# Start of the expert phase: four w1 units of expert 0 kept in freed buffers, expert 1 loaded earlier, raw ring order, bias row and semaphores rearranged

A Trainium2 kernel in raw Bass, reviewed for correctness before it was run.

## The reference

~~~python
import jax, jax.numpy as jnp
from jax import lax
import numpy as np
D_MODEL = 1024
BATCH = 1
SEQ = 512
DEPTH = 1
HEAD_DIM = 64
MIX_WIDTH = D_MODEL
RWKV_WIDTH = MIX_WIDTH // 2
FOX_WIDTH = MIX_WIDTH - RWKV_WIDTH
RWKV_HEADS = RWKV_WIDTH // HEAD_DIM
FOX_HEADS = FOX_WIDTH // HEAD_DIM
DECAY_LORA = 64
AAA_LORA = 64
GATE_LORA = 128
RWKV_IN = 3 * RWKV_WIDTH + DECAY_LORA + AAA_LORA + GATE_LORA
FOX_IN = 3 * FOX_WIDTH + FOX_HEADS
IN_WIDTH = RWKV_IN + FOX_IN
RWKV_SPLITS = [RWKV_WIDTH, 2 * RWKV_WIDTH, 3 * RWKV_WIDTH,
               3 * RWKV_WIDTH + DECAY_LORA, 3 * RWKV_WIDTH + DECAY_LORA + AAA_LORA]
FOX_SPLITS = [FOX_WIDTH, 2 * FOX_WIDTH, 3 * FOX_WIDTH]
Q_BLOCK = 128
N_EXPERTS = 32
TOP_K = 4
D_FF = D_MODEL
MOE_BLOCK = 128
SWIGLU_ALPHA = 1.702
SWIGLU_LIMIT = 7.0
RMS_EPS = 1e-5
RWKV_GN_EPS = 64e-5
kernel_name = "hymba_rwkv7_fox_moe_layer"
def rms_norm(x, g, eps=RMS_EPS):
    xf = x.astype(jnp.float32)
    y = xf * lax.rsqrt(jnp.mean(xf * xf, axis=-1, keepdims=True) + eps)
    return (y * g.astype(jnp.float32)).astype(x.dtype)
def rwkv7_group(u, mu, w0, w_up, a0, a_up, g_up, k_k, k_a, r_k, ln_w, ln_b):
    B, T, _ = u.shape
    H, N = RWKV_HEADS, HEAD_DIM
    u = u.astype(jnp.float32)
    u_prev = jnp.pad(u[:, :-1], ((0, 0), (1, 0), (0, 0)))
    u = u + (u_prev - u) * mu
    r, k, v, wl, al, gl = jnp.split(u, RWKV_SPLITS, axis=-1)
    w = -jax.nn.softplus(-(w0 + jnp.tanh(wl) @ w_up)) - 0.5
    decay = jnp.exp(-jnp.exp(w))
    a = jax.nn.sigmoid(a0 + al @ a_up)
    g = jax.nn.sigmoid(gl) @ g_up
    kk = (k * k_k).reshape(B, T, H, N)
    kk = kk / jnp.maximum(jnp.sqrt(jnp.sum(kk * kk, axis=-1, keepdims=True)), 1e-12)
    k = k * (1.0 + (a - 1.0) * k_a)
    r, k, v, decay, a = (t.reshape(B, T, H, N) for t in (r, k, v, decay, a))
    def step(S, inp):
        r_t, w_t, k_t, v_t, kk_t, a_t = inp
        s_kk = jnp.einsum('bhvk,bhk->bhv', S, kk_t)
        S = (S * w_t[:, :, None, :]
             - s_kk[..., None] * (kk_t * a_t)[:, :, None, :]
             + v_t[..., None] * k_t[:, :, None, :])
        return S, jnp.einsum('bhvk,bhk->bhv', S, r_t)
    S0 = jnp.zeros((B, H, N, N), jnp.float32)
    seq_inputs = tuple(jnp.moveaxis(t, 1, 0) for t in (r, decay, k, v, kk, a))
    _, y = lax.scan(step, S0, seq_inputs)
    y = jnp.moveaxis(y, 0, 1)
    mean = jnp.mean(y, axis=-1, keepdims=True)
    var = jnp.mean(jnp.square(y - mean), axis=-1, keepdims=True)
    y = ((y - mean) * lax.rsqrt(var + RWKV_GN_EPS)).reshape(B, T, RWKV_WIDTH) * ln_w + ln_b
    bonus = jnp.sum(r * k * r_k, axis=-1, keepdims=True) * v
    return (y + bonus.reshape(B, T, RWKV_WIDTH)) * g
def fox_group(u, f_bias, out_g):
    B, T, _ = u.shape
    H, Dh = FOX_HEADS, HEAD_DIM
    q, k, v, fl = jnp.split(u.astype(jnp.float32), FOX_SPLITS, axis=-1)
    q = q.reshape(B, T, H, Dh) * (Dh ** -0.5)
    k = k.reshape(B, T, H, Dh)
    v = v.reshape(B, T, H, Dh)
    log_f = jax.nn.log_sigmoid(fl + f_bias)
    c = jnp.transpose(jnp.cumsum(log_f, axis=1), (0, 2, 1))
    key_pos = jnp.arange(T)
    def query_block(i):
        start = i * Q_BLOCK
        qb = lax.dynamic_slice_in_dim(q, start, Q_BLOCK, axis=1)
        cb = lax.dynamic_slice_in_dim(c, start, Q_BLOCK, axis=2)
        s = jnp.einsum('bqhd,bkhd->bhqk', qb, k) + cb[..., :, None] - c[..., None, :]
        q_pos = start + jnp.arange(Q_BLOCK)
        s = jnp.where(key_pos[None, :] <= q_pos[:, None], s, -jnp.inf)
        p = jax.nn.softmax(s, axis=-1)
        return jnp.einsum('bhqk,bkhd->bqhd', p, v)
    o = lax.map(query_block, jnp.arange(T // Q_BLOCK))
    o = jnp.transpose(o, (1, 0, 2, 3, 4)).reshape(B, T, H, Dh)
    o = o * lax.rsqrt(jnp.mean(o * o, axis=-1, keepdims=True) + RMS_EPS)
    return o.reshape(B, T, FOX_WIDTH) * out_g
def clamped_swiglu(h):
    glu, lin = h[..., ::2], h[..., 1::2]
    glu = jnp.minimum(glu, SWIGLU_LIMIT)
    lin = jnp.clip(lin, -SWIGLU_LIMIT, SWIGLU_LIMIT)
    return glu * jax.nn.sigmoid(SWIGLU_ALPHA * glu) * (lin + 1.0)
def moe_ffn(h, router_w, router_b, w1, b1, w2, b2):
    B, T, D = h.shape
    n_tok = B * T
    n_slots = n_tok * TOP_K
    xt = h.reshape(n_tok, D)
    logits = (xt @ router_w + router_b).astype(jnp.float32)
    top_val, top_idx = lax.top_k(logits, TOP_K)
    gates = jax.nn.softmax(top_val, axis=-1)
    flat_e = top_idx.reshape(-1)
    order = jnp.argsort(flat_e)
    sorted_e = flat_e[order]
    sorted_tok = (order // TOP_K).astype(jnp.int32)
    sorted_gate = gates.reshape(-1)[order]
    sizes = jnp.bincount(flat_e, length=N_EXPERTS).astype(jnp.int32)
    padded = (sizes + MOE_BLOCK - 1) // MOE_BLOCK * MOE_BLOCK
    starts = jnp.cumsum(sizes) - sizes
    pad_ends = jnp.cumsum(padded)
    pad_starts = pad_ends - padded
    dest = pad_starts[sorted_e] + jnp.arange(n_slots, dtype=jnp.int32) - starts[sorted_e]
    n_pad = n_slots + N_EXPERTS * MOE_BLOCK
    n_blocks = n_pad // MOE_BLOCK
    slot_tok = jnp.zeros((n_pad,), jnp.int32).at[dest].set(sorted_tok)
    slot_gate = jnp.zeros((n_pad,), jnp.float32).at[dest].set(sorted_gate)
    block_start = jnp.arange(n_blocks, dtype=jnp.int32) * MOE_BLOCK
    block_e = jnp.minimum(jnp.searchsorted(pad_ends, block_start, side='right'), N_EXPERTS - 1)
    def expert_block(args):
        tok, gate, e = args
        hid = xt[tok] @ w1[e] + b1[e]
        out = clamped_swiglu(hid) @ w2[e] + b2[e]
        return out * gate[:, None].astype(out.dtype)
    outs = lax.map(expert_block, (slot_tok.reshape(n_blocks, MOE_BLOCK),
                                  slot_gate.reshape(n_blocks, MOE_BLOCK), block_e))
    y = jnp.zeros((n_tok, D), outs.dtype).at[slot_tok].add(outs.reshape(n_pad, D))
    return y.reshape(B, T, D).astype(h.dtype)
def setup_inputs(seed: int = 0) -> dict:
    key = jax.random.key(seed)
    ks = jax.random.split(key, 25)
    L = DEPTH
    f32 = jnp.float32
    def nrm(k, shape, scale):
        return scale * jax.random.normal(k, shape, f32)
    return {
        "x": jax.random.normal(ks[0], (BATCH, SEQ, D_MODEL), f32),
        "attn_norm_g": 1.0 + nrm(ks[1], (L, D_MODEL), 0.02),
        "w_in": nrm(ks[2], (L, D_MODEL, IN_WIDTH), D_MODEL ** -0.5),
        "rwkv_mu": jax.random.uniform(ks[3], (L, RWKV_IN), f32),
        "rwkv_w0": jax.random.uniform(ks[4], (L, RWKV_WIDTH), f32, -6.0, -0.5),
        "rwkv_w_up": nrm(ks[5], (L, DECAY_LORA, RWKV_WIDTH), 0.5 * DECAY_LORA ** -0.5),
        "rwkv_a0": nrm(ks[6], (L, RWKV_WIDTH), 0.5),
        "rwkv_a_up": nrm(ks[7], (L, AAA_LORA, RWKV_WIDTH), AAA_LORA ** -0.5),
        "rwkv_g_up": nrm(ks[8], (L, GATE_LORA, RWKV_WIDTH), GATE_LORA ** -0.5),
        "rwkv_k_k": 0.85 + nrm(ks[9], (L, RWKV_WIDTH), 0.02),
        "rwkv_k_a": 1.0 + nrm(ks[10], (L, RWKV_WIDTH), 0.02),
        "rwkv_r_k": nrm(ks[11], (L, RWKV_HEADS, HEAD_DIM), 0.1),
        "rwkv_ln_w": 1.0 + nrm(ks[12], (L, RWKV_WIDTH), 0.02),
        "rwkv_ln_b": nrm(ks[13], (L, RWKV_WIDTH), 0.01),
        "fox_f_bias": jax.random.uniform(ks[14], (L, FOX_HEADS), f32, 1.0, 4.0),
        "fox_out_g": 1.0 + nrm(ks[15], (L, FOX_WIDTH), 0.02),
        "w_out": nrm(ks[16], (L, MIX_WIDTH, D_MODEL), MIX_WIDTH ** -0.5),
        "ffn_norm_g": 1.0 + nrm(ks[17], (L, D_MODEL), 0.02),
        "router_w": nrm(ks[18], (L, D_MODEL, N_EXPERTS), D_MODEL ** -0.5),
        "router_b": nrm(ks[19], (L, N_EXPERTS), 0.01),
        "expert_w1": nrm(ks[20], (L, N_EXPERTS, D_MODEL, 2 * D_FF), D_MODEL ** -0.5),
        "expert_b1": nrm(ks[21], (L, N_EXPERTS, 2 * D_FF), 0.01),
        "expert_w2": nrm(ks[22], (L, N_EXPERTS, D_FF, D_MODEL), D_FF ** -0.5),
        "expert_b2": nrm(ks[23], (L, N_EXPERTS, D_MODEL), 0.01),
        "final_norm_g": 1.0 + nrm(ks[24], (D_MODEL,), 0.02),
    }
def reference(x, attn_norm_g, w_in, rwkv_mu, rwkv_w0, rwkv_w_up, rwkv_a0, rwkv_a_up,
              rwkv_g_up, rwkv_k_k, rwkv_k_a, rwkv_r_k, rwkv_ln_w, rwkv_ln_b,
              fox_f_bias, fox_out_g, w_out, ffn_norm_g, router_w, router_b,
              expert_w1, expert_b1, expert_w2, expert_b2, final_norm_g):
    for l in range(DEPTH):
        h = rms_norm(x, attn_norm_g[l])
        u = h @ w_in[l]
        y_rwkv = rwkv7_group(u[..., :RWKV_IN], rwkv_mu[l], rwkv_w0[l], rwkv_w_up[l],
                             rwkv_a0[l], rwkv_a_up[l], rwkv_g_up[l], rwkv_k_k[l],
                             rwkv_k_a[l], rwkv_r_k[l], rwkv_ln_w[l], rwkv_ln_b[l])
        y_fox = fox_group(u[..., RWKV_IN:], fox_f_bias[l], fox_out_g[l])
        mix = jnp.concatenate([y_rwkv.astype(x.dtype), y_fox.astype(x.dtype)], axis=-1)
        x = x + mix @ w_out[l]
        x = x + moe_ffn(rms_norm(x, ffn_norm_g[l]), router_w[l], router_b[l],
                        expert_w1[l], expert_b1[l], expert_w2[l], expert_b2[l])
    return rms_norm(x, final_norm_g)
_drawn_inputs = setup_inputs
def setup_inputs(seed=0):
    import zlib
    import numpy as np
    out = dict(_drawn_inputs(seed))
    spreads = {}
    factors = {'rwkv_w_up': 2.772,
     'rwkv_k_k': 3.683,
     'rwkv_ln_w': 3.328,
     'rwkv_ln_b': 6.506,
     'expert_b1': 8.0,
     'expert_b2': 8.0,
     'final_norm_g': 2.852}
    for name, (base, spread) in spreads.items():
        noise = np.random.default_rng([zlib.crc32(name.encode()), seed]).standard_normal(out[name].shape)
        drawn = base * np.exp(spread * noise) if base else spread * noise
        out[name] = __import__('jax').numpy.asarray(drawn.astype(out[name].dtype))
    for name, factor in factors.items():
        out[name] = (out[name] * factor).astype(out[name].dtype)
    return out
~~~

## The kernel before

This version passed the check below.

Parts that the change does not touch are left out, as marked.

~~~python
import concourse.bass as bass
from concourse import mybir
from contextlib import ExitStack
import math
def hymba_layer(nc, x, attn_norm_g, w_in, mu, w0, w_up, a0, a_up, g_up, k_k, k_a, r_k, ln_w, ln_b,
                f_bias, out_g, w_out, ffn_norm_g, router_w, router_b, w1, b1, w2, b2, final_norm_g, out):
    f32 = mybir.dt.float32
    f32r = mybir.dt.float32r
    bf16 = mybir.dt.bfloat16
    i32 = mybir.dt.int32
    u32 = mybir.dt.uint32
    ALU = mybir.AluOpType
    ACT = mybir.ActivationFunctionType
    AX = mybir.AxisListType.X
    P = 128
    T, D = x.shape[1], x.shape[2]
    TT, KT = T // P, D // P
    H, N = r_k.shape[1], r_k.shape[2]
    HW = H * N
    JT = HW // P
    LORA = w_up.shape[1]
    C = P
    NC = T // C
    MID = C // 2
    FOX0 = 3 * HW + 2 * LORA + g_up.shape[1]
    E, F2 = router_w.shape[2], w1.shape[3]
    FT = F2 // 2 // P
    TOPK = 4
    NS = 96
    EXTRA = -(-T // NS) - 1
    NOVF = 22
    assert NOVF >= T * TOPK // NS and NOVF % 2 == 0
    NB = E + NOVF
    CH = 6
    CW = 512
    CB = 32
    NG = NS // CB
    HC = CW // 2
    assert F2 == 4 * CW and NG * CB == NS
    W1U, W2U = KT, FT // 2
    UNITS = W1U + W2U
    FIRST = UNITS - W1U
    RAW = UNITS
    GLU_TOP = 7.0 / (1.0 + math.exp(-1.702 * 7.0))
    NPOS = NS * (EXTRA + 1)
    SPREAD = 16
    AT_E = (E - 1) % SPREAD * (NS // SPREAD) + (E - 1) // SPREAD
    assert NOVF + 2 <= E - 4
    KAPPA = 0.6065306597126334
    LEVELS = 7
    LOW = 4
    DB = 1 << LOW
    ND = C // DB
    RMS_EPS, GN_EPS = 1e-5, 64e-5
    SPARE = P
    slot_tokens = nc.dram_tensor("slot_tokens", [NPOS * E, 2], i32).ap()
    diag_in = nc.dram_tensor("diag_in", [JT, ND, 2 * NC, DB, DB], f32).ap()
    diag_out = nc.dram_tensor("diag_out", [2, ND, NC * H // 2, DB, DB], f32).ap()
    h2_rows = nc.dram_tensor("h2_rows", [T + SPARE, D], f32).ap()
    x_sum = nc.dram_tensor("x_sum", [T + SPARE, D], f32).ap()
    ctx = ExitStack()
    with ctx:
        end_of = {}
        def sb(name, shape, dt=f32):
            tensor = ctx.enter_context(nc.sbuf_tensor(name, shape, dt))
# ... lines 66 to 69 left out
        def sem(name):
            return ctx.enter_context(nc.semaphore(name))
        slots = sb("slots", [P, CH, KT, CW])
        xs = sb("xs", [P, TT, D])
        hT = sb("hT", [P, KT, T])
        AR = sb("AR", [P, JT, NC, 2 * C])
        BK = sb("BK", [P, JT, NC, 2 * C])
        qk = sb("qk", [P, 2, JT, T])
        shiftbuf = sb("shiftbuf", [P, 2, T + 1])
        def region(t2d, off, size):
            return t2d[:, off:off + size]
        slot_flat = [slots[:, s].rearrange("p k f -> p (k f)") for s in range(CH)]
        S4 = KT * CW
        decay_s, decay_c = (slot_flat[3].rearrange("p (j a t) -> p a j t", a=2, j=JT)[:, a] for a in range(2))
        vT = region(slot_flat[4], 0, JT * T).rearrange("p (j t) -> p j t", j=JT)
        aT = region(slot_flat[4], JT * T, JT * T).rearrange("p (j t) -> p j t", j=JT)
        G = region(slot_flat[5], 0, TT * HW).rearrange("p (t c) -> p t c", t=TT)
# ... lines 87 to 96 left out
        w_in_raw = [region(slot_flat[0], n * 2 * D, 2 * D).rearrange("p (k f) -> p k f", k=KT) for n in range(2)]
        u_hi, u_lo = ([rounded(f"u_{nm}{n}", "slots", CH * S4, S4 + (2 * o + n) * D, [P, KT, P]) for n in range(2)]
                      for o, nm in enumerate(("hi", "lo")))
        fqk = xs[:, :, :].rearrange("p t d -> p (t d)").rearrange("p (a j t) -> p a j t", a=2, j=JT)
# ... lines 101 to 108 left out
        HB = C // 2
        UP, DOWN = slice(0, HB), slice(HB, C)
# ... lines 111 to 113 left out
        CT = region(slot_flat[4], JT * T, 2 * H * C).rearrange("p (q h t) -> p q h t", q=2, h=H)
        XT = region(slot_flat[2], 0, NC * H * C).rearrange("p (f q h t) -> p q f h t", f=2, q=NC, h=H // 2)
# ... lines 116 to 120 left out
        Lf, CTf, XTf = region(s3, 0, 2 * H * C), region(slot_flat[4], JT * T, 2 * H * C), slot_flat[2]
        def per_chunk(usual, last):
            return [usual] * (NC - 1) + [last]
        KAR = per_chunk(*(region(m, 0, H * 2 * C).rearrange("p (h t) -> p h t", h=H) for m in (qkf, CTf)))
        BR = per_chunk(*(region(m, o, H * C).rearrange("p (h t) -> p h t", h=H) for m, o in ((qkf, 2 * H * C), (Lf, 0))))
        MV = per_chunk(region(qkf, 3 * H * C + HW, HW), region(Lf, H * C + HW, HW))
# ... lines 127 to 130 left out
        U = per_chunk(region(fv2, TT * HW + 2 * HW, HW), region(XTf, HW, HW))
        sbf = shiftbuf[:, :, :].rearrange("p b t -> p (b t)")
        V = [region(sbf, HW, HW), region(sbf, 0, HW)]
# ... lines 134 to 136 left out
        ST = region(s3, 2 * H * C + 2 * HW, JT * P).rearrange("p (j v) -> p j v", j=JT)
        STc = region(s3, 2 * H * C + 3 * HW, JT * N).rearrange("p (j v) -> p j v", j=JT)
        STt = region(s3, 2 * H * C + 3 * HW + JT * N, JT * N).rearrange("p (j v) -> p j v", j=JT)
        ARf = AR[:, :, :, :].rearrange("p j c t -> p (j c t)")
        BKf = BK[:, :, :, :].rearrange("p j c t -> p (j c t)")
        hTf = hT[:, :, :].rearrange("p k t -> p (k t)")
        hrow = region(BKf, 0, 2 * D).rearrange("p (b d) -> p b d", b=2)
        h2row = region(qkf, 0, TT * D).rearrange("p (t d) -> p t d", t=TT)
        junk = region(ARf, 0, D)
        g1row = region(ARf, D, D)[0:1]
        ones_row = region(ARf, 2 * D, P)[0:1]
        busy = region(ARf, 3 * D, P)
        squares = region(BKf, 2 * D, D)
        xg = region(slot_flat[0], 0, 2 * D).rearrange("p (b d) -> p b d", b=2)
        last_junk = region(slot_flat[0], 0, D)
        def gated(ap):
            return ap.rearrange("p (g f) -> p g f", g=NG)
        act, glu_t = (gated(region(slot_flat[0], n * D, NG * HC)) for n in (2, 3))
        lin_t = gated(region(sbf, 0, NG * HC))
        g2row = region(BKf, 3 * D, D)
        sig = gated(region(BKf, 0, NG * HC))
        inner = gated(region(qk[:, :, :, :].rearrange("p a j t -> p (a j t)"), 0, NG * CW))
        qkx = qk[:, :, :, :].rearrange("p a j t -> p (a j t)")
        bias_row = region(qkx, NG * CW, CW)
        bias_raw = [region(qkx, (NG + 1 + n) * CW, CW)[0:P:CB] for n in range(2)]
        bias_of = [region(qkx, (NG + 1 + n) * CW, CW) for n in range(2)]
        xT = [region(BKf, 3 * CW + n * KT * P, KT * NS).rearrange("p (k s) -> p k s", s=NS) for n in range(2)]
        BW = JT * NC * 2 * C
        actT = [region(m, 3 * D, KT * NS).rearrange("p (k s) -> p k s", s=NS) for m in (qkx, hTf)]
        def halves_of(t):
            return t.rearrange("p (b k) s -> p b k s", b=2)
        pair_of = [ARf.rearrange("p (k f) -> p k f", k=KT)] + [slots[:, r] for r in (1, 4, 5, 2, 3)]
        raw = [pair_of[r // 2][:, r % 2 * 4:r % 2 * 4 + 4, :] for r in range(RAW)]
        onehot = region(BKf, 0, TT * TOPK * E).rearrange("p (t k e) -> p t k e", t=TT, e=E)
        slotk = region(BKf, CW, TT * TOPK * E).rearrange("p (t k e) -> p t k e", t=TT, e=E)
        gatesT = rounded("gatesT", "BK", BW, 2 * CW, [3 * E, T])
        sum_back = [region(slot_flat[4], n * D, D) for n in range(TT)]
        slot0, slot1 = (region(sbf, n * TT * NS, TT * NS).rearrange("p (t s) -> p t s", t=TT) for n in range(2))
        ob = region(hTf, 0, 2 * D).rearrange("p (b d) -> p b d", b=2)
        gfin = region(hTf, 2048, D)
        outb = [region(hTf, 3072, D), region(hTf, 0, D), region(hTf, D, D), region(slot_flat[0], D, D)]
        gates_at = region(sbf, NG * HC, NG * 2 * E).rearrange("p (g e) -> p g e", g=NG)
        VR = {}
        vrow = 0
        for nm, src in (("g1", attn_norm_g), ("mu", mu), ("w0", w0), ("a0", a0), ("kk", k_k), ("ka", k_a),
                        ("rk", r_k), ("og", out_g), ("g2", ffn_norm_g)):
            n = 1
            for d in src.shape:
                n *= d
# ... lines 186 to 194 left out
        lnb = sb("lnb", [P, HW])
        b2r = [rounded(f"b2r_{nm}", nm, HW, 0, [3 * E, CW]) for nm in ("lnw", "lnb")]
        rw = sb("rw", [P, KT, E])
        rb = sb("rb", [P, E])
# ... lines 199 to 202 left out
        OFF = (TT - 1) * P
# ... lines 204 to 206 left out
        DW = 2 * DB * DB
        dblock = stepm[:, 0:DW].rearrange("p (f r c) -> p f r c", f=2, c=DB)
        dprod = stepm[:, OFF + 2 * P:OFF + 4 * P].rearrange("p (f x) -> p f x", f=2)
        dinv = levmask[:, 0:LOW, :].rearrange("p l c -> p (l c)").rearrange("p (f r c) -> p f r c", f=2, c=DB)
        y_part = [m[0:2 * CB] for m in (lnw[:, :], lnb[:, :], stepm[:, 0:CW])]
        b2_half = [stepm[0:3 * E, 0:CW], levmask[:, :, :].rearrange("p l c -> p (l c)")[0:3 * E, 0:CW]]
        identb = sb("identb", [P, P], bf16)
        causal = sb("causal", [P, P], bf16)
# ... lines 215 to 238 left out
        tokid = sb("tokid", [P, TT], i32)
        lg = sb("lg", [P, TT, E])
        m8 = sb("m8", [P, TT, 8])
        i8 = sb("i8", [P, TT, 8], u32)
# ... lines 243 to 277 left out
        banks = ctx.enter_context(nc.psum_tensor("banks", [P, 8, 512], f32))
        bank = [banks[:, b, :] for b in range(8)]
        hid = banks[:, 2:2 + NG, :]
        table_bank = 0
        HID, Y0 = 2, 2 + NG
        g1_banks = banks[:, 6:8, :].rearrange("p b f -> p (b f)")
        b2_banks = banks[:, 6:8, :]
# ... lines 285 to 372 left out
        xg_loaded = [sem(f"xg_loaded{q}") for q in range(2)]
        raw_loaded = [sem(f"raw_loaded{r}") for r in range(RAW)]
        g2_in = sem("g2_in")
        bias_raised = sem("bias_raised")
        unit_used = sem("unit_used")
        xt_full = sem("xt_full")
        x_ready = sem("x_ready")
        first_half_turned = sem("first_half_turned")
        hid_free = sem("hid_free")
        sig_ready = sem("sig_ready")
        gate_parts_ready = sem("gate_parts_ready")
        act_ready = sem("act_ready")
        a_ready = sem("a_ready")
        x_turned = sem("x_turned")
        bias_spread = sem("bias_spread")
        y_part_ready = sem("y_part_ready")
        gates_spread = sem("gates_spread")
        store_done = [sem(f"store_done{q}") for q in range(2)]
        gfin_in = sem("gfin_in")
        normed = sem("normed")
        out_ready = sem("out_ready")
        out_stored = [sem(f"out_stored{t}") for t in range(TT)]
        plan, uses = {}, [0] * 8
        def put(name, b):
            plan[name] = (b, uses[b])
            uses[b] += 1
        U_ORDER = [12, 13, 14, 15, 0, 1, 2, 3, 4, 5, 6, 7, 8, 9, 10, 11, 16, 17, 18, 19, 20, 21, 22, 23, 24, 25]
        L_BEHIND = [19, 21, 23, 24]
        for tt in range(TT):
            for half in range(2):
                put(("hT", tt, half), 2 * tt + half)
        put(("vec",), 7)
        nrot = 0
        def rot(name):
            nonlocal nrot
            put(name, nrot % 8)
            nrot += 1
# ... lines 410 to 432 left out
        FOX_STEPS = len(units) + 2
        FOX_ALONE = 4
# ... lines 435 to 448 left out
        def between(a, b):
            st, taken = [], 0
            for n, stage in enumerate(a):
                st.append(stage)
                while taken * len(a) < (n + 1) * len(b) and taken < len(b):
                    st.append(b[taken])
                    taken += 1
# ... lines 456 to 473 left out
        rwkv_stages += [("MV", 3), ("o", 0, 0), ("U", 3), ("Yfrom", 3), ("o", 0, 1), ("yT", 2), ("Y", 3),
                        ("o", 1, 0), ("h2T", 0, 0), ("h2T", 0, 1), ("o", 1, 1), ("lg", 0), ("yT", 3),
                        ("pos", 0), ("o", 2, 0), ("h2T", 1, 0), ("h2T", 1, 1), ("o", 2, 1), ("lg", 1),
                        ("h2T", 2, 0), ("h2T", 2, 1), ("pos", 1), ("o", 3, 0), ("lg", 2), ("h2T", 3, 0),
                        ("pos", 2), ("o", 3, 1), ("x0", 0), ("h2T", 3, 1), ("lg", 3), ("x0", 1),
                        ("pos", 3), ("x0", 2), ("index1", 0), ("x0", 3)]
        def turned_in(tt):
# ... lines 481 to 485 left out
        for st in rwkv_stages:
# ... lines 487 to 490 left out
            elif kind == "foxT":
                if 1 <= tt <= len(units):
                    put(("PT", *units[tt - 1]), 2)
            elif kind in ("X0", "P", "X", "XT") and tt < 2:
                put(st, 4 + 2 * tt + nth_of[tt] % 2)
                nth_of[tt] += 1
# ... lines 497 to 505 left out
            elif kind in ("U", "state", "yT"):
                put(st, 6)
            elif kind in ("vt", "bt", "kt", "KAR", "BR", "MV") and tt < 3:
                put(st, 4 + nth_of["p"] % (4 if tt == 0 and kind in ("KAR", "BR") else 2))
                nth_of["p"] += 1
            elif kind not in ("Y", "x0", "frms", "fscale"):
                put(st, nth_of["r"] % 6)
                nth_of["r"] += 1
        def filled(eng, *name):
            b, n = plan[name]
            eng.wait_ge(bank_full[b], n + 1)
        def emptied(eng, *name):
            b, n = plan[name]
            eng.wait_ge(bank_free[b], n + 1)
        def free_of(name):
            return bank_free[plan[name][0]]
        def wait_loaded(eng, i, n):
            eng.wait_ge(raw_loaded[n % RAW], i * (2 * UNITS // RAW * 16) + (n // RAW + 1) * 16)
        def wait_used(eng, i, n):
            eng.wait_ge(unit_used, i * (2 * UNITS) + (n + 1 + RAW))
        block = ctx.enter_context(nc.Block())
        W1_T = w1[0].rearrange("e (k p) f -> p e k f", p=P)
        W2_T = w2[0].rearrange("e (p j h) f -> p e j (h f)", p=P, h=2)
        def load_w1(eng, e, k, n):
            eng.dma_start(raw[n % RAW].rearrange("p (k c) f -> p k (c f)", k=1),
                          W1_T[:, bass.ds(e, 1), k:k + 1, :].rearrange("p a k f -> p (a k) f"))\
               .then_inc(raw_loaded[n % RAW], 16)
        def load_w2(eng, e, j, n):
            eng.dma_start(raw[n % RAW].rearrange("p (k c) f -> p k (c f)", k=1),
                          W2_T[:, bass.ds(e, 1), j:j + 1, :].rearrange("p a k f -> p (a k) f"))\
               .then_inc(raw_loaded[n % RAW], 16)
        def load_bias(eng, e, q):
            eng.dma_start(bias_raw[q], b1[0, bass.ds(e, 1), :].rearrange("a (j f) -> (a j) f", j=4)).then_inc(bias_loaded[q], 16)
        @block.sync
        def _(sp):
            sp.dma_start(xs[:, 0, :], x[0, 0:P, :]).then_inc(x_in[0], 16)
            sp.dma_start(g1row, attn_norm_g).then_inc(g1_in, 16)
            for tt in range(1, TT):
                sp.dma_start(xs[:, tt, :], x[0, tt * P:(tt + 1) * P, :]).then_inc(x_in[tt], 16)
            w_in_v = w_in[0].rearrange("(k p) f -> p k f", p=P)
            def load_w_in(n):
                o = U_ORDER[2 * n] * P
                sp.dma_start(w_in_raw[n % 2], w_in_v[:, :, o:o + 2 * P]).then_inc(w_in_loaded[n % 2], 16)
# ... lines 549 to 597 left out
            for half in range(2):
                if half == 0:
                    filled(sp, "S", *units[-1])
                    for tt in range(TT):
                        sp.dma_start(xs[:, tt, :], x[0, tt * P:(tt + 1) * P, :]).then_inc(x_in[tt], 16)
                    filled(sp, "foT", TT - 1)
                else:
                    filled(sp, "XT", TT - 1, LEVELS - 1, 1)
                sp.dma_start(slots[:, half], w_out_v[:, :, half * CW:(half + 1) * CW]).then_inc(w_out_loaded[half], 16)
            filled(sp, "Y", TT - 1)
            sp.dma_start(g2row, ffn_norm_g.to_broadcast([P, D])).then_inc(g2_in, 16)
            for g in range(2):
                for n in range(3):
                    sp.dma_start(b2_half[g][n * E:(n + 1) * E], b2[0, :, g * CW:(g + 1) * CW]).then_inc(b2_in, 16)
            filled(sp, "yT", TT - 1)
            emptied(sp, "Y", TT - 1)
            for r in range(FIRST):
                sp.sem_inc(raw_loaded[r], 16)
            for k in range(W1U):
                load_w1(sp, 0, k, FIRST + k)
            for u in (0, 1):
                load_w1(sp, 1, u, UNITS + u)
            for tt in range(TT):
                for half in range(2):
                    emptied(sp, "o", tt, half)
                if tt < TT - 1:
                    sp.wait_ge(hrow_ready, TT + tt + 1)
                else:
                    for u in (2, 3):
                        load_w1(sp, 1, u, UNITS + u)
                    sp.wait_ge(rows_scaled, 1)
                sp.dma_start(h2_rows[tt * P:(tt + 1) * P, :], h2row[:, tt, :]).then_inc(h2_stored[tt], 16)
            for tt in range(TT):
                sp.wait_ge(h2_stored[tt], 16)
            sp.wait_ge(xt_full, 2)
            for q in range(2):
                load_bias(sp, q, q)
            def next_units(i, q, e, e_before, begun=0):
                for u in range(begun, UNITS):
                    n = q * UNITS + u
                    wait_used(sp, i, n - RAW)
                    if u == 2:
                        load_bias(sp, e, q)
                    if u < W1U:
                        load_w1(sp, e, u, n)
                    else:
                        load_w2(sp, e_before, u - W1U, n)
            next_units(0, 1, 1, 0, FIRST)
            with sp.Fori(1, E // 2) as i:
                for q in range(2):
                    next_units(i, q, i * 2 + q, i * 2 + (q - 1))
            for j in range(W2U):
                wait_used(sp, E // 2, j - RAW)
                load_w2(sp, E - 1, j, j)
            sp.wait_ge(tables_ready, 1)
            npairs = sp.value_load(pairs_i[0:1, 0:1], min_val=E // 2, max_val=NB // 2)
            with sp.Fori(E // 2, NB // 2) as i:
                with sp.If(i < npairs):
                    for q in range(2):
                        e = sp.value_load(blkexp[0:1, bass.ds(i * 2 + (q - E), 1)], min_val=0, max_val=E - 1)
                        for u in range(UNITS):
                            n = W2U + q * UNITS + u
                            wait_used(sp, i, n - RAW)
                            if u == 2:
                                load_bias(sp, e, q)
                            if u < W1U:
                                load_w1(sp, e, u, n)
                            else:
                                load_w2(sp, e, u - W1U, n)
            for q in range(2):
                sp.wait_ge(store_done[q], npairs * 16 + 16)
            for tt in range(TT):
                sp.dma_start(sum_back[tt], x_sum[tt * P:(tt + 1) * P, :]).then_inc(sum_in[tt], 16)
            for tt in range(TT):
                sp.wait_ge(out_ready, tt + 1)
                sp.dma_start(out[0, tt * P:(tt + 1) * P, :], outb[tt]).then_inc(out_stored[tt], 16)
            for tt in range(TT):
                sp.wait_ge(out_stored[tt], 16)
        @block.gpsimd
        def _(pool):
            steps = [0]
            def step(ins):
                steps[0] += 1
                ins.then_inc(pool_step, 1)
                pool.wait_ge(pool_step, steps[0])
            def select(dst, pattern, op, fill, base, cm):
                step(nc.gpsimd.affine_select(out=dst, in_=dst, compare_op=op, fill=fill, base=base,
                                             pattern=pattern, channel_multiplier=cm))
            step(nc.gpsimd.memset(busy, 0.0))
            step(nc.gpsimd.memset(eps[:, 0:1], RMS_EPS))
            step(nc.gpsimd.memset(eps[:, 1:2], GN_EPS))
            step(nc.gpsimd.memset(ones_row, 1.0))
            step(nc.gpsimd.memset(ident[:, :], 0.0))
# ... lines 691 to 794 left out
            for st in rwkv_stages:
                kind, tt = st[0], st[1]
                if kind == "X0" or kind == "P" and st[2] < LEVELS - 1:
                    lv, hf = LOW if kind == "X0" else st[2] + 1, st[-1]
                    if lv == LOW:
# ... lines 800 to 804 left out
                    nc.gpsimd.tensor_tensor(CT[:, tt % 2, 4 * hf:4 * hf + 4].rearrange("p (j g) t -> p j g t", g=2), L_halves[hf][:, tt],
                                            levmask[:, lv, :].unsqueeze(1).unsqueeze(1).to_broadcast([C, 2, 2, C]), ALU.mult)\
                        .then_inc(ct_ready, 1)
                if kind == "fox" and 7 <= tt < 7 + DB // 2:
                    if tt == 7:
                        pool.wait_ge(diag_read[1], 16)
                    for s in range(DB - 1 - 2 * (tt - 7), max(DB - 3 - 2 * (tt - 7), 0), -1):
                        substitute(1, s)
                if kind == "yT" and tt >= 2:
                    scale_y(tt)
                if st in (("KAR", 1, 0, 0), ("KAR", 2, 0, 0)):
# ... lines 816 to 836 left out
            pool.wait_ge(idx_in, 16)
            def gather(b, q, last_row=T, first=False):
                if not first:
                    pool.wait_ge(x_turned, b - 2)
# ... lines 841 to 844 left out
                pool.indirect_dma_start(xg[0:NS, q, :], None, h2_rows,
                                        bass.IndirectOffsetOnAxis(ap=idx[:, q:q + 1], axis=0),
                                        bounds_check=last_row, oob_is_err=False)\
                    .then_inc(xg_loaded[q], 16)
            def add_rows(i, q, b):
# ... lines 850 to 854 left out
                pool.indirect_dma_start(x_sum, bass.IndirectOffsetOnAxis(ap=idy[:, q:q + 1], axis=0),
                                        ob[0:NS, q, :], None, compute_op=ALU.add,
                                        bounds_check=T, oob_is_err=False).then_inc(store_done[q], 16)
            pool.sem_inc(idy_copied, 1)
            gather(2, 0, T + SPARE - 1, True)
# ... lines 860 to 898 left out
        def _(act):
# ... lines 900 to 1100 left out
            def x_copy_first():
                act.wait_ge(first_half_turned, 1)
                nc.scalar.copy(halves_of(xT[0])[:, 0], first_turned[:, 0]).then_inc(x_ready, 1)
                act.wait_ge(xt_full, 2)
                nc.scalar.copy(halves_of(xT[0])[:, 1], first_turned[:, 1]).then_inc(x_ready, 1)
            def move_part(b, i, n_after, first_bank=Y0):
                act.wait_ge(y_scaled, b + 1)
# ... lines 1108 to 1147 left out
        def _(pe):
# ... lines 1149 to 1155 left out
            pe.sem_inc(unit_used, RAW + FIRST)
            def keep_busy(b, count):
                for _ in range(count):
                    nc.tensor.matmul(bank[b][:, 0:P], busy[:, :], busy[:, :], start=True, stop=True)
# ... lines 1160 to 1314 left out
            def positions(tt):
# ... lines 1316 to 1320 left out
                if tt == TT - 1:
                    for t2 in range(TT):
                        ins = nc.tensor.matmul(ps[:, E:2 * E], ones_b[:, :], Msel[:, t2, :], start=False, stop=(t2 == TT - 1),
                                               skip_group_check=True)
                end(ins, "pos", tt)
            def first_tokens(tt):
# ... lines 1327 to 1335 left out
                for k in range(KT):
                    ins = nc.tensor.matmul(bank[6 + k // 4][:, (k % 4) * NS:(k % 4 + 1) * NS], h2row[:, tt, k * P:(k + 1) * P],
                                           slot0[:, tt, :], start=(tt == 0 and k % 4 == 0), stop=(tt == TT - 1),
                                           skip_group_check=True)
                    if tt == TT - 1 and k == KT // 2 - 1:
                        ins.then_inc(first_half_turned, 1)
                if tt == TT - 1:
# ... lines 1343 to 1349 left out
            for st in rwkv_stages:
# ... lines 1351 to 1426 left out
                elif kind == "MV":
# ... lines 1428 to 1430 left out
                    for h in range(H):
                        nc.tensor.matmul(ps[:, h * N:(h + 1) * N], KAR[tt][:, h, 0:C], V[q][:, h * N:(h + 1) * N],
                                         start=(h == 0), stop=False, skip_group_check=True)
                    pe.wait_ge(state_ready, tt + 1)
                    for j in range(JT):
                        ins = nc.tensor.matmul(ps[:, j * P:(j + 1) * P], AR[:, j, tt, 0:C], ST[:, j, :],
                                               start=False, stop=True, skip_group_check=True)
                    end(ins, *st)
                elif kind == "U":
# ... lines 1440 to 1447 left out
                elif kind == "Yfrom":
                    ps = begin("Y", tt)
                    for j in range(JT):
                        nc.tensor.matmul(ps[:, j * P:(j + 1) * P], AR[:, j, tt, C:2 * C], ST[:, j, :],
                                         start=(j == 0), stop=False, skip_group_check=True)
                    for h in range(H):
                        nc.tensor.matmul(ps[:, h * N:(h + 1) * N], KAR[tt][:, h, C:2 * C], V[q][:, h * N:(h + 1) * N],
                                         start=False, stop=False, skip_group_check=True)
                elif kind == "state":
                    ps = begin(*st)
# ... lines 1458 to 1460 left out
                    for h, j, lo in heads:
                        hv = slice(h * N, (h + 1) * N)
                        nc.tensor.matmul(ps[lo:lo + N, j * N:(j + 1) * N], Ktok[tt][:, hv], V[q][:, hv], start=True, stop=False)
                        ins = nc.tensor.matmul(ps[lo:lo + N, j * N:(j + 1) * N], Btok[tt][:, hv], U[tt][:, hv], start=False, stop=True)
                    end(ins, *st)
                elif kind == "Y":
                    emptied(pe, "U", tt)
                    pe.wait_ge(scores_masked, 6 * tt + 6)
                    for h in range(H):
                        hv = slice(h * N, (h + 1) * N)
                        ins = nc.tensor.matmul(bank[7][:, hv], BR[tt][:, h, :], U[tt][:, hv], start=False, stop=True,
                                               skip_group_check=True)
                    end(ins, *st)
# ... lines 1474 to 1479 left out
                elif kind == "o":
# ... lines 1481 to 1487 left out
                    for k in range(KT):
                        if k == 6 and inside(tt, st[2]) is not None:
                            positions(inside(tt, st[2]))
                        ins = nc.tensor.matmul(ps[:, :], hT[:, k, tt * P:(tt + 1) * P], slots[:, st[2], k, :],
                                               start=(k == 0), stop=(k == KT - 1))
                    end(ins, *st)
# ... lines 1494 to 1504 left out
                elif kind == "h2T":
# ... lines 1506 to 1510 left out
                    end(ins, *st)
                elif kind == "lg":
                    pe.wait_ge(rw_ready, 1)
                    emptied(pe, "h2T", tt, 0)
# ... lines 1515 to 1523 left out
            def gate_transposes():
                pe.wait_ge(gates_set, TT)
                for tt in range(TT):
                    ins = nc.tensor.transpose(bank[6][0:3 * E, tt * P:(tt + 1) * P],
                                              all_gates[:, tt].rearrange("p n e -> p (n e)"), ident[:, :])
                ins.then_inc(gT_full, 1)
            def b2_product(tt):
                if tt == 0:
                    pe.wait_ge(gatesT_split, 2)
                else:
                    pe.wait_ge(b2_taken, tt)
                for half in range(2):
                    ins = nc.tensor.matmul(bank[6 + half][:, :], gatesT[:, tt * P:(tt + 1) * P],
                                           b2r[half][:, :], start=True, stop=True)
                ins.then_inc(b2_full, 1)
            def w1_unit(i, n, k, q):
                wait_loaded(pe, i, n)
                for g in range(NG):
                    for j in range(4):
                        ins = nc.tensor.matmul(bank[HID + g][j * CB:(j + 1) * CB, :], xT[q][:, k, g * CB:(g + 1) * CB],
                                               raw[n % RAW][:, j, :], start=(k == 0), stop=(k == KT - 1))
                ins.then_inc(unit_used, 1)
            def w2_unit(i, n, j, q, first_bank=Y0):
                wait_loaded(pe, i, n)
                for g in range(NG):
                    for c in range(4):
                        ins = nc.tensor.matmul(bank[first_bank + g][c * CB:(c + 1) * CB, :],
                                               actT[q][:, 2 * j + c // 2, g * CB:(g + 1) * CB],
                                               raw[n % RAW][:, c, :], start=(j == 0), stop=(j == W2U - 1))
                ins.then_inc(unit_used, 1)
            def w2_block(i, q):
                pe.wait_ge(a_ready, i * 2 + q)
                for j in range(W2U):
                    w2_unit(i, q * UNITS + W1U + j, j, 1 - q)
            def block_work(i, q, overflow=False):
                b = i * 2 + q
                pe.wait_ge(hid_free, b)
                pe.wait_ge(x_turned, b)
                for k in range(W1U):
                    w1_unit(i, q * UNITS + k, k, q)
                    if k == 2 and overflow:
                        overflow_rows()
                pe.wait_ge(y_scaled, b)
                w2_block(i, q)
            pe.wait_ge(x_ready, 1)
            for k in range(W1U):
                if k == 4:
                    pe.wait_ge(x_ready, 2)
                w1_unit(0, FIRST + k, k, 0)
            def first_block():
                gate_transposes()
                pe.wait_ge(hid_free, 1)
                pe.wait_ge(x_turned, 1)
                for k in range(W1U):
                    w1_unit(0, UNITS + k, k, 1)
                    if k in (3, 4, 5, 6):
                        b2_product(k - 3)
                pe.wait_ge(b2_taken, TT)
                w2_block(0, 1)
            def overflow_rows():
                pe.wait_ge(ovf_diag_ready, 1)
                nc.tensor.matmul(bank[table_bank][:, 0:2 * E], ones_b[0:E, :], ovf_diag[:, :, :].rearrange("p n e -> p (n e)"),
                                 start=True, stop=True).then_inc(ovf_full, 1)
            first_block()
            for q in range(2):
# ... lines 1589 to 1595 left out
            for j in range(W2U):
                w2_unit(E // 2, j, j, 1, HID)
            pe.wait_ge(y_scaled, E + 1)
            pe.wait_ge(tables_ready, 1)
            npairs = pe.value_load(pairs_i[0:1, 0:1], min_val=E // 2, max_val=NB // 2)
            with pe.Fori(E // 2, NB // 2) as i:
                with pe.If(i < npairs):
                    for q in range(2):
                        b, n = i * 2 + q, W2U + q * UNITS
                        pe.wait_ge(hid_free, b)
                        pe.wait_ge(x_turned, b)
                        for k in range(W1U):
                            w1_unit(i, n + k, k, q)
                        pe.wait_ge(a_ready, b + 1)
                        pe.wait_ge(y_scaled, b + 1)
                        for j in range(W2U):
                            w2_unit(i, n + W1U + j, j, q)
        @block.vector
        def _(dve):
# ... lines 1615 to 1736 left out
            for j in range(JT):
                A_, R_, B_, K_ = AR[:, j, :, 0:C], AR[:, j, :, C:2 * C], BK[:, j, :, 0:C], BK[:, j, :, C:2 * C]
# ... lines 1739 to 1782 left out
            def fox_step(i):
                if i < len(units) and i % 2 == 0:
                    for n in (i, i + 1):
                        filled(dve, "S", *units[n])
# ... lines 1787 to 1969 left out
            def spread_bias(i, b, q):
                dve.wait_ge(bias_loaded[q], i * 16 + 16)
                dve.sem_inc(waited, 1)
                nc.vector.stream_shuffle(bias_row, bias_of[q], [0] * CB).then_inc(bias_spread, 1)
                dve.wait_ge(bias_spread, b + 1)
                tensor_scalar(bias_row[:, 1:CW:2], bias_row[:, 1:CW:2], 1.0, None, ALU.add).then_inc(bias_raised, 1)
            def add_parts(b, q, stores, first_bank=Y0):
                dve.wait_ge(store_done[q], stores * 16)
                for g in range(NG):
                    dve.wait_ge(y_part_ready, b * NG + (g + 1))
                    for half in range(2):
                        at = slice(half * CB, (half + 1) * CB)
# ... lines 1982 to 1985 left out
            def spread_gates(cols):
# ... lines 1987 to 1989 left out
                ins.then_inc(gates_spread, 1)
            def swiglu(i, b, n, first=False):
                wait_used(dve, i, n)
                dve.wait_ge(bias_raised, b + 1)
                tensor_tensor(inner, hid, bias_row.unsqueeze(1).to_broadcast([P, NG, CW]), ALU.add).then_inc(hid_free, 1)
                if not first:
                    dve.wait_ge(a_ready, b)
# ... lines 1997 to 2001 left out
                nc.vector.scalar_tensor_tensor(act, glu_t, GLU_TOP, lin_t, ALU.min, ALU.mult).then_inc(act_ready, 1)
            def block_work(i, q, overflow=False):
                b = i * 2 + q
                add_parts(i * 2 + (q - 2), q, i)
# ... lines 2006 to 2093 left out
_INS = ['x', 'attn_norm_g', 'w_in', 'rwkv_mu', 'rwkv_w0', 'rwkv_w_up', 'rwkv_a0', 'rwkv_a_up', 'rwkv_g_up',
        'rwkv_k_k', 'rwkv_k_a', 'rwkv_r_k', 'rwkv_ln_w', 'rwkv_ln_b', 'fox_f_bias', 'fox_out_g', 'w_out',
        'ffn_norm_g', 'router_w', 'router_b', 'expert_w1', 'expert_b1', 'expert_w2', 'expert_b2', 'final_norm_g']
_OUTS = [((1, 512, 1024), 'float32')]
def kernel(**inputs):
# ... lines 2099 to 2104 left out
    for name in _INS:
        a = _np.ascontiguousarray(inputs[name])
        arrays[f"in_{name}_dram"] = a
        args.append(nc.dram_tensor(f"in_{name}_dram", a.shape, _mybir.dt.from_np(a.dtype), kind="ExternalInput").ap())
    for i, (shape, dtype) in enumerate(_OUTS):
        dt = _mybir.dt.from_np(_np.dtype(dtype))
        args.append(nc.dram_tensor(f"out_{i}_dram", shape, dt, kind="ExternalOutput").ap())
# ... lines 2112 to 2116 left out
~~~

## The change

The change loads weights further ahead at the start of the expert phase. Four of expert 0's eight w1 units go into memory that attention and routing have just released: half of `slots[0]`, both halves of `hT` and part of `qk`. The ring slots this frees let all eight w1 units of expert 1 load before the first block begins. The ring order, the start count `FIRST`, the bias row's place and the semaphores are adjusted to match, and the final stores share one semaphore to pay for the new ones.

~~~diff
--- before.py
+++ after.py
@@ -38,9 +38,10 @@
     HC = CW // 2
     assert F2 == 4 * CW and NG * CB == NS
     W1U, W2U = KT, FT // 2
     UNITS = W1U + W2U
-    FIRST = UNITS - W1U
+    KEPT = 4
+    FIRST = UNITS - (W1U - KEPT)
     RAW = UNITS
     GLU_TOP = 7.0 / (1.0 + math.exp(-1.702 * 7.0))
     NPOS = NS * (EXTRA + 1)
     SPREAD = 16
@@ -156,18 +157,20 @@
         g2row = region(BKf, 3 * D, D)
         sig = gated(region(BKf, 0, NG * HC))
         inner = gated(region(qk[:, :, :, :].rearrange("p a j t -> p (a j t)"), 0, NG * CW))
         qkx = qk[:, :, :, :].rearrange("p a j t -> p (a j t)")
-        bias_row = region(qkx, NG * CW, CW)
+        bias_row = region(BKf, 3 * D + 2 * P, CW)
         bias_raw = [region(qkx, (NG + 1 + n) * CW, CW)[0:P:CB] for n in range(2)]
         bias_of = [region(qkx, (NG + 1 + n) * CW, CW) for n in range(2)]
         xT = [region(BKf, 3 * CW + n * KT * P, KT * NS).rearrange("p (k s) -> p k s", s=NS) for n in range(2)]
         BW = JT * NC * 2 * C
         actT = [region(m, 3 * D, KT * NS).rearrange("p (k s) -> p k s", s=NS) for m in (qkx, hTf)]
         def halves_of(t):
             return t.rearrange("p (b k) s -> p b k s", b=2)
-        pair_of = [ARf.rearrange("p (k f) -> p k f", k=KT)] + [slots[:, r] for r in (1, 4, 5, 2, 3)]
+        pair_of = [slots[:, 2], slots[:, 3], ARf.rearrange("p (k f) -> p k f", k=KT), slots[:, 1], slots[:, 4], slots[:, 5]]
         raw = [pair_of[r // 2][:, r % 2 * 4:r % 2 * 4 + 4, :] for r in range(RAW)]
+        kept = [region(m, o, 2 * D).rearrange("p (c f) -> p c f", c=4)
+                for m, o in ((slot_flat[0], 2 * D), (hTf, 0), (hTf, 2 * D), (qkx, 0))]
         onehot = region(BKf, 0, TT * TOPK * E).rearrange("p (t k e) -> p t k e", t=TT, e=E)
         slotk = region(BKf, CW, TT * TOPK * E).rearrange("p (t k e) -> p t k e", t=TT, e=E)
         gatesT = rounded("gatesT", "BK", BW, 2 * CW, [3 * E, T])
         sum_back = [region(slot_flat[4], n * D, D) for n in range(TT)]
@@ -390,9 +393,10 @@
         store_done = [sem(f"store_done{q}") for q in range(2)]
         gfin_in = sem("gfin_in")
         normed = sem("normed")
         out_ready = sem("out_ready")
-        out_stored = [sem(f"out_stored{t}") for t in range(TT)]
+        out_stored = sem("out_stored")
+        kept_loaded = [sem(f"kept_loaded{t}") for t in range(3)]
         plan, uses = {}, [0] * 8
         def put(name, b):
             plan[name] = (b, uses[b])
             uses[b] += 1
@@ -529,8 +533,13 @@
         def load_w1(eng, e, k, n):
             eng.dma_start(raw[n % RAW].rearrange("p (k c) f -> p k (c f)", k=1),
                           W1_T[:, bass.ds(e, 1), k:k + 1, :].rearrange("p a k f -> p (a k) f"))\
                .then_inc(raw_loaded[n % RAW], 16)
+        kept_of = [0, 1, 1, 2]
+        def load_kept(eng, m):
+            eng.dma_start(kept[m].rearrange("p (k c) f -> p k (c f)", k=1),
+                          W1_T[:, 0:1, W1U - KEPT + m:W1U - KEPT + m + 1, :].rearrange("p a k f -> p (a k) f"))\
+               .then_inc(kept_loaded[kept_of[m]], 16)
         def load_w2(eng, e, j, n):
             eng.dma_start(raw[n % RAW].rearrange("p (k c) f -> p k (c f)", k=1),
                           W2_T[:, bass.ds(e, 1), j:j + 1, :].rearrange("p a k f -> p (a k) f"))\
                .then_inc(raw_loaded[n % RAW], 16)
@@ -612,24 +621,31 @@
             filled(sp, "yT", TT - 1)
             emptied(sp, "Y", TT - 1)
             for r in range(FIRST):
                 sp.sem_inc(raw_loaded[r], 16)
-            for k in range(W1U):
+            for k in range(W1U - KEPT):
                 load_w1(sp, 0, k, FIRST + k)
-            for u in (0, 1):
+            for u in range(6):
                 load_w1(sp, 1, u, UNITS + u)
             for tt in range(TT):
                 for half in range(2):
                     emptied(sp, "o", tt, half)
+                    if tt == TT - 1 and half == 0:
+                        load_kept(sp, 0)
                 if tt < TT - 1:
                     sp.wait_ge(hrow_ready, TT + tt + 1)
                 else:
-                    for u in (2, 3):
+                    for u in (6, 7):
                         load_w1(sp, 1, u, UNITS + u)
                     sp.wait_ge(rows_scaled, 1)
                 sp.dma_start(h2_rows[tt * P:(tt + 1) * P, :], h2row[:, tt, :]).then_inc(h2_stored[tt], 16)
+            filled(sp, "lg", TT - 1)
+            for m in (1, 2):
+                load_kept(sp, m)
             for tt in range(TT):
                 sp.wait_ge(h2_stored[tt], 16)
+            sp.wait_ge(x_ready, 1)
+            load_kept(sp, 3)
             sp.wait_ge(xt_full, 2)
             for q in range(2):
                 load_bias(sp, q, q)
             def next_units(i, q, e, e_before, begun=0):
@@ -669,11 +685,10 @@
             for tt in range(TT):
                 sp.dma_start(sum_back[tt], x_sum[tt * P:(tt + 1) * P, :]).then_inc(sum_in[tt], 16)
             for tt in range(TT):
                 sp.wait_ge(out_ready, tt + 1)
-                sp.dma_start(out[0, tt * P:(tt + 1) * P, :], outb[tt]).then_inc(out_stored[tt], 16)
-            for tt in range(TT):
-                sp.wait_ge(out_stored[tt], 16)
+                sp.dma_start(out[0, tt * P:(tt + 1) * P, :], outb[tt]).then_inc(out_stored, 16)
+            sp.wait_ge(out_stored, 16 * TT)
         @block.gpsimd
         def _(pool):
             steps = [0]
             def step(ins):
@@ -1535,14 +1550,20 @@
                 for half in range(2):
                     ins = nc.tensor.matmul(bank[6 + half][:, :], gatesT[:, tt * P:(tt + 1) * P],
                                            b2r[half][:, :], start=True, stop=True)
                 ins.then_inc(b2_full, 1)
-            def w1_unit(i, n, k, q):
+            def kept_unit(m):
+                pe.wait_ge(kept_loaded[kept_of[m]], 16 * kept_of[:m + 1].count(kept_of[m]))
+                for g in range(NG):
+                    for j in range(4):
+                        nc.tensor.matmul(bank[HID + g][j * CB:(j + 1) * CB, :], xT[0][:, W1U - KEPT + m, g * CB:(g + 1) * CB],
+                                         kept[m][:, j, :], start=False, stop=False)
+            def w1_unit(i, n, k, q, last=KT - 1):
                 wait_loaded(pe, i, n)
                 for g in range(NG):
                     for j in range(4):
                         ins = nc.tensor.matmul(bank[HID + g][j * CB:(j + 1) * CB, :], xT[q][:, k, g * CB:(g + 1) * CB],
-                                               raw[n % RAW][:, j, :], start=(k == 0), stop=(k == KT - 1))
+                                               raw[n % RAW][:, j, :], start=(k == 0), stop=(k == last))
                 ins.then_inc(unit_used, 1)
             def w2_unit(i, n, j, q, first_bank=Y0):
                 wait_loaded(pe, i, n)
                 for g in range(NG):
@@ -1565,12 +1586,14 @@
                         overflow_rows()
                 pe.wait_ge(y_scaled, b)
                 w2_block(i, q)
             pe.wait_ge(x_ready, 1)
-            for k in range(W1U):
-                if k == 4:
-                    pe.wait_ge(x_ready, 2)
+            for k in range(W1U - KEPT - 1):
                 w1_unit(0, FIRST + k, k, 0)
+            pe.wait_ge(x_ready, 2)
+            for m in range(KEPT):
+                kept_unit(m)
+            w1_unit(0, UNITS - 1, W1U - KEPT - 1, 0, W1U - KEPT - 1)
             def first_block():
                 gate_transposes()
                 pe.wait_ge(hid_free, 1)
                 pe.wait_ge(x_turned, 1)
~~~

## The check

The check is the build for the chip, then a run in the instruction-level simulator with its race detector on. The run must end, and the outputs must be finite and agree with the reference within bounds. The ways it can end:

A. it passes
B. a data race: two accesses to the same memory (SBUF, PSUM or DRAM) that nothing orders, a PSUM bank conflict among them
C. a semaphore race: a wait that different increments can meet, or an increment or clear that is not ordered with a wait and can change what the wait sees
D. deadlock or hang: instructions wait on each other for ever, whether the build finds the cycle, the simulator stops, or the run times out
E. NaN or inf turns up in an output or on the way
F. wrong values: finite, but they differ from the reference by more than the check allows
G. a read of memory that was never written or still holds another tile's data, or an access out of bounds
H. the build refuses the kernel: no space, an operand or instruction that the hardware rules do not allow, or a check of the builder such as low-precision accumulation
I. the chip stops the program with an error

## The review, before the run

**Ring arithmetic.** `UNITS` is 12, so `FIRST` goes from 4 to 8.
- `pe.sem_inc(unit_used, RAW + FIRST)` gives 20. Expert 0's ring units are n = 8..11, and `wait_used(0, 8)` asks for 21, `wait_used(0, 11)` for 24. Kept units do not increment, so this agrees.
- `raw_loaded[0..7]` get 16 by `sem_inc` and 16 from expert 1's loads, and n = 12..19 wait for 32. `raw_loaded[8..11]` reach 16 for n = 8..11.
- `next_units(0, 1, 1, 0, FIRST)` now starts at u = 8, after the `range(6)` and `(6, 7)` loads, and only fetches w2 of expert 0.

**Ring memory.** Slots 2 to 5 and AR were already loaded at this point in the old order. `slots[1]` is still raw 6 and 7 only after `emptied(sp, "o", 3, 1)`. Safe.

**PSUM group.** Units k = 0..2 run first with `start` at k = 0. Then come the kept rows 4..7 with `start=False, stop=False`, then k = 3 with `last` = 3. `x_ready` 2 is awaited before rows 4..7 of `xT[0]`. Each product is added once.

**Kept buffers.**
- `kept[0]`, `slot_flat[0]` 2048..4096: loaded after `emptied(sp, "o", tt, half)` for (3, 0), the last use of w_out half 0. It overlaps `act` and `glu_t`, which the first `swiglu` writes only after unit 11, and PE reads the kept data before that unit.
- `kept[1]` and `kept[2]`, all of `hT`: loaded after `filled(sp, "lg", TT - 1)`. `ob` and `actT[1]` are written later through PE's results. `gfin` lies in `kept[2]`, and its load is in lines left out. This is a smaller doubt.
- `kept[3]`, `qkx` 0..2048, is `h2row` of tiles 0 and 1. The stores are awaited through `h2_stored`. PE's reads of those tiles precede `first_half_turned`, which ACT follows with `x_ready`. `inner` is written after unit 11.

**Bias row.** It moves to BK 3328..3840. `xT[1]` ends at 2560 + 768 = 3328, so there is no overlap. It lies in `g2row`, whose use ends before `xt_full`, and the bias load waits for `xt_full`.

**Final stores.** One `out_stored` awaited at the total 64 is sound, because no intermediate value is used.

**Deadlock.** SP's waits on `lg`, `x_ready` and `h2_stored` depend on nothing SP does later. No cycle was found.

**Kept semaphores, the least trusted place.** `kept_of = [0, 1, 1, 2]` makes units 1 and 2 share `kept_loaded[1]`. SP issues both back to back in `for m in (1, 2): load_kept(sp, m)`, with no wait between them, and each adds 16.

The PE wait is `16 * kept_of[:m + 1].count(kept_of[m])`. That is 16 for m = 0, 16 for m = 1, 32 for m = 2 and 16 for m = 3.

The 32 is the total and is safe. The 16 for m = 1 is an intermediate value with two DMAs in flight. The load of `kept[2]` can supply some of those 16, and PE would then read `kept[1]`, `hTf` 0..2048, before it has landed.

Issuing both from SP does not help. The Trainium skill, "DMA: Bandwidth & Descriptors", says completion is not FIFO per issuing engine. It also warns that a later DMA's increments can satisfy an earlier DMA's threshold when both share a semaphore.

The other intermediate DMA waits in view, such as `raw_loaded` and `bias_loaded`, have one transfer in flight per semaphore. Waiting for 32 before unit 1 as well, or a separate semaphore, would close this.

The values would probably come out right in a run that completes in issue order. The race detector should still object to the wait itself, and it might instead report the `kept[1]` write against the matmul read.

Chances: A 14%, B 12%, C 66%, D 3%, E 1%, F 2%, G 1%, H 1%, I 0%.

Forecast: C.

## The result

The version failed with a semaphore race.

~~~text
SemaphoreRace: PE (I-5127) waits for semaphore $254 kept_loaded1 >= 16, which can be met by SP (I-231) (incremented it to 16) and also by SP (I-232) (incremented it to 32): on hardware the wait may pass after either.
~~~

## The repair

A later version passed the same check. Against the failing version:

~~~diff
--- before.py
+++ after.py
@@ -1546,19 +1546,19 @@
                 if tt == 0:
                     pe.wait_ge(gatesT_split, 2)
                 else:
                     pe.wait_ge(b2_taken, tt)
                 for half in range(2):
                     ins = nc.tensor.matmul(bank[6 + half][:, :], gatesT[:, tt * P:(tt + 1) * P],
                                            b2r[half][:, :], start=True, stop=True)
                 ins.then_inc(b2_full, 1)
             def kept_unit(m):
-                pe.wait_ge(kept_loaded[kept_of[m]], 16 * kept_of[:m + 1].count(kept_of[m]))
+                pe.wait_ge(kept_loaded[kept_of[m]], 16 * kept_of.count(kept_of[m]))
                 for g in range(NG):
                     for j in range(4):
                         nc.tensor.matmul(bank[HID + g][j * CB:(j + 1) * CB, :], xT[0][:, W1U - KEPT + m, g * CB:(g + 1) * CB],
                                          kept[m][:, j, :], start=False, stop=False)
             def w1_unit(i, n, k, q, last=KT - 1):
                 wait_loaded(pe, i, n)
                 for g in range(NG):
                     for j in range(4):
                         ins = nc.tensor.matmul(bank[HID + g][j * CB:(j + 1) * CB, :], xT[q][:, k, g * CB:(g + 1) * CB],
~~~

## Why

**The lines.** Two kept loads share one semaphore, through `kept_of = [0, 1, 1, 2]` and `.then_inc(kept_loaded[kept_of[m]], 16)`. SP issues them back to back in `for m in (1, 2):` / `load_kept(sp, m)`, with nothing between them that waits for the first to finish. PE waits with `pe.wait_ge(kept_loaded[kept_of[m]], 16 * kept_of[:m + 1].count(kept_of[m]))`.

**The arithmetic.** The prefix count gives these thresholds:
- m = 0: `[0].count(0)` is 1, so `kept_loaded[0]` >= 16.
- m = 1: `[0, 1].count(1)` is 1, so `kept_loaded[1]` >= 16.
- m = 2: `[0, 1, 1].count(1)` is 2, so `kept_loaded[1]` >= 32.
- m = 3: `[0, 1, 1, 2].count(2)` is 1, so `kept_loaded[2]` >= 16.

Only m = 1 waits for 16 on `kept_loaded1`, so the wait in the message, `PE (I-5127)`, is the one in `kept_unit(1)`. Only two DMAs increment that semaphore, the loads of `kept[1]` and `kept[2]`. They are the tool's `SP (I-231) (incremented it to 16)` and `SP (I-232) (incremented it to 32)`.

The prefix count supposes that the first 16 to arrive come from the first load issued. Nothing establishes that. The count says how much has arrived, not which transfer it came from. In the simulated run the first load did bring the count to 16. The checker objects because the second load's increment can meet the same wait, and then PE would read `kept[1]` without its own load being known to be finished.

**The repair.** One line changes: `16 * kept_of[:m + 1].count(kept_of[m])` becomes `16 * kept_of.count(kept_of[m])`. The threshold is now the total for the semaphore. It is 16 for m = 0 and m = 3, as before, and 32 for both m = 1 and m = 2. The count cannot reach 32 until both loads have finished, so passing the wait proves that `kept[1]` and `kept[2]` are both there.

This cures the fault and does not merely silence the check, because the wait now implies the data it guards. The price is that unit 1 may start later, since it also waits for the load of `kept[2]`. No timing is shown.

A separate semaphore for each kept unit would also separate the two loads. That is not run, and it needs one more semaphore, which is not shown to be free. A wait on SP between the two loads is not run either.

**What has nothing to do with it.** The repair leaves every other line of the change as it was: `FIRST`, the order of `pair_of`, the places of the kept buffers and of `bias_row`, the earlier loads of expert 1, and the product order with `last`. The repaired version passes with all of them.

The merged `out_stored` is a useful contrast. Four stores share that semaphore and SP waits only for `16 * TT`, the total. It stays in the passing version.

**What is not settled.** No output of the failing version is shown, so it is open whether its values were right. The message reports the ambiguous wait and not a read of unfinished data.

## On a chip

It could do harm on a chip: the Trainium skill, "DMA: Bandwidth & Descriptors", says that a later DMA's engine completions can fill an earlier DMA's threshold when two in flight share a semaphore, and reports stale data read this way on trn2. Here PE could multiply by old bytes in `kept[1]` and give wrong hidden values for expert 0. How often the timing of this kernel would allow it is not shown, as no chip run is.

## The review in hindsight

The review named the fault and chose the right letter. The deciding step was to evaluate the wait for each m and to set apart total from part: "The 32 is the total and is safe. The 16 for m = 1 is an intermediate value with two DMAs in flight." Before that it had noted that no wait stood between the two loads, and after it that issue from one engine gives no order of completion. It also proposed the cure that the repair uses, waiting for 32 before unit 1.

It passed `out_stored` on the same test, because that wait is for the total of 64. The repaired version bears this out, and it bears out the review's closing of the other suspicions as far as this check goes.

One slip did not matter. "`slots[1]` is still raw 6 and 7" reads as though the numbers were unchanged, but in the old `pair_of` that buffer was raw 2 and 3. The ordering claim it served, that the load comes after `emptied(sp, "o", 3, 1)`, holds. The remark that values would probably come out right is not shown by any run.

## What to carry to other kernels

When several DMAs are put on one semaphore, list every wait on it. For a wait for less than the total, check that the later DMAs are not issued until the earlier ones are known to have finished; issue order on one engine does not ensure that. Two ways to remove this ambiguity are to wait for the total, as the passing repair does, or to give each transfer in flight its own semaphore, as the Trainium skill's DMA page advises. A threshold computed from a prefix count deserves to be written out value by value.
